# A change to a kernel

A Trainium2 kernel in raw Bass. Each change is traced through the code before it is run; then its result is given, and at the end why.

## The inputs

From the reference program:

~~~python
D_MODEL = 1024
BATCH = 1
SEQ = 256
DEPTH = 1
CTX_LEN = 256
GRID_W = 64
POOL_WINDOWS = (2, 4, 8, 16)
POOL_GROUPS = len(POOL_WINDOWS)
POOL_GROUP_DIM = 128
POOL_WIDTH = POOL_GROUPS * POOL_GROUP_DIM
GLA_HEADS = 4
GLA_DK = D_MODEL // 2
GLA_DV = D_MODEL
GLA_HK = GLA_DK // GLA_HEADS
GLA_HV = GLA_DV // GLA_HEADS
GLA_GATE_RANK = 16
GLA_GATE_NORMALIZER = 16.0
GLA_CHUNK = 64
N_BRANCHES = 2
IN_WIDTHS = (POOL_WIDTH, GLA_DK, GLA_DK, GLA_DV, GLA_DV, N_BRANCHES * D_MODEL, 2 * GLA_GATE_RANK)
IN_SPLITS = tuple(int(s) for s in np.cumsum(IN_WIDTHS)[:-1])
D_IN = int(sum(IN_WIDTHS))
N_GROUPS = 4
EXPERTS_PER_GROUP = 8
N_EXPERTS = N_GROUPS * EXPERTS_PER_GROUP
TOP_K_IN_GROUP = 2
D_EXPERT = D_MODEL // 2
MOD_CHUNKS = 6
EPS = 1e-6
DEPTH_2 = 2
HEAD_DIM = 64
N_MIXERS = 2
MOBA_HEADS = 16
MOBA_BLOCK = 256
MOBA_TOPK = 3
MOBA_Q_CHUNK = 32
DIL_GROUPS = ((128, 1), (512, 4), (2048, 16))
DIL_HEADS_PER_GROUP = 4
DIL_HEADS = DIL_HEADS_PER_GROUP * len(DIL_GROUPS)
def setup_inputs(seed=0):
    out = dict(first_inputs(seed))
    for name, value in second_inputs(seed + 1).items():
        if name != "x":
            out[name + "_2"] = value
    return out
def setup_inputs(seed=0):
    import zlib
    import numpy as np
    out = dict(_drawn_inputs(seed))
    spreads = {}
    factors = {'c_ctx': 3.33,
     'norm1_g': 3.456,
     'gla_a2_f': 3.613,
     'gla_a2_b': 3.747,
     'gla_onorm_g': 6.762,
     'pool_scale': 3.187,
     'router_grp_b': 64.0,
     'router_exp_b': 64.0,
     'norm2_g': 8.0}
    for name, (base, spread) in spreads.items():
        noise = np.random.default_rng([zlib.crc32(name.encode()), seed]).standard_normal(out[name].shape)
        drawn = base * np.exp(spread * noise) if base else spread * noise
        out[name] = jnp.asarray(drawn.astype(out[name].dtype))
    for name, factor in factors.items():
        out[name] = (out[name] * factor).astype(out[name].dtype)
    return out
~~~

## The kernel

This version passes the check below. Parts that the changes do not touch are left out, as marked.

~~~python
import numpy as np
import concourse.bass as bass
from concourse import mybir
from contextlib import ExitStack
P = 128
D = 1024
KT = D // P
T = 256
TT = T // P
CH = 64
NCH = T // CH
NH = 4
HV = 256
DK = NH * P
RANK = 16
POOLG = 4
WINDOWS = (2, 4, 8, 16)
NE, NG, EG = 32, 4, 8
DE = 512
FF = 4096
SLAB = 4096
HD = 64
MOBA_H, DIL_H, DIL_SLOTS = 16, 12, 4
DIL = ((128, 1), (512, 4), (2048, 16))
EPS, LN_EPS = 1e-6, 1e-5
ALPHA = 4.0 ** 0.25
# ... lines 27 to 30 left out
SC_W = 384
# ... lines 32 to 43 left out
        lo = np.clip(t % CH - w // 2, 0, CH)
        hi = np.clip(t % CH + w // 2, 0, CH)
        inside = chunk & (s % CH >= lo) & (s % CH < hi)
        parts[f"pool{g}"] = inside / (hi - lo) - (s == t)
    half = HD // 2
# ... lines 49 to 57 left out
    parts["cos"] = np.tile(np.cos(ang).astype(np.float32).T, (4, 1))
    parts["sin"] = np.tile(np.sin(ang).astype(np.float32).T, (4, 1))
# ... lines 60 to 66 left out
    at, cols, n = {}, [], 0
    for name, a in parts.items():
        a = np.asarray(a, np.float32)
        at[name] = (n, a.shape[1])
# ... lines 71 to 82 left out
CONST_AT, _ = constants()
# ... lines 84 to 92 left out
SETS = ([(h,) for h in range(MOBA_H)], [tuple(j + DIL_SLOTS * g for g in range(3)) for j in range(DIL_SLOTS)])
# ... lines 94 to 100 left out
    order = [("mod", s) for s in range(4)]
# ... lines 102 to 112 left out
def bank_plan():
    order = [("vectors", 0, "V")]
# ... lines 115 to 143 left out
    order += [("rank", 0, "V")]
    order += [("moe", (turn, kind, j), o) for turn in range(TURNS) for kind, j, o in TURN]
    order += [("norm", 3, "A")]
# ... lines 147 to 154 stand in the diff
            if i + 1 < len(sets):
                order += [(f"sc{l}", (i + 1, j), "V") for j in range(len(sets[i]))]
# ... lines 157 to 163 stand in the diff
        order += [("mean", 2 * l + 1, "V"), ("norm", 5 + 2 * l, "A")]
    order += [("out", i, "A") for i in range(4)]
    return order
# ... lines 167 to 176 stand in the diff
    AX = mybir.AxisListType
    ctx = ExitStack()
    with ctx:
        def sem(name):
            return ctx.enter_context(nc.semaphore(name))
        def sb(name, shape):
            return ctx.enter_context(nc.sbuf_tensor(name, shape, F32))
        NC = sum(w for _, w in CONST_AT.values())
        const = sb("const", [P, NC])
        def C(name):
            o, w = CONST_AT[name]
# ... lines 188 to 200 stand in the diff
        RING = 4
        slot = [at(SLAB * i, SLAB) for i in range(RING)]
        xT = at(16 * K1, KT, T)
        hT = at(18 * K1, KT, T)
        sq = at(20 * K1, KT, T)
# ... lines 206 to 237 left out
        ys = at(o_ + 4608, D)
        dslab = [at((30 + 4 * j) * K1, SLAB) for j in range(3)]
        dhid = at(42 * K1, 4, T)
# ... lines 241 to 263 stand in the diff
        lrT = at(36 * K1, 4, T)[0:RANK]
        decay = sb("decay", [P, 2, NH, NCH])
        oss = sb("oss", [P, TT, NH])
# ... lines 267 to 283 left out
        OPENED = 2
        ring = ctx.enter_context(nc.psum_tensor("ring", [P, RB, 512], F32))
        acc = ctx.enter_context(nc.psum_tensor("acc", [P, KT, T], F32))
# ... lines 287 to 289 left out
        masks_in = sem("masks_in")
        landed = [sem(f"slab_landed{i}") for i in range(RING)]
        used = sem("slab_used")
        bank_full = sem("bank_full")
        freed = {"V": sem("bank_freed_by_vector"), "A": sem("bank_freed_by_scalar")}
        d_landed = sem("dense_slabs_landed")
        d_used = sem("dense_expert_used")
        d_full = sem("dense_bank_full")
        d_act = sem("dense_scalar_done")
# ... lines 299 to 305 stand in the diff
        def freed_by(g):
            return freed[OWNER[g]], sum(o == OWNER[g] for o in OWNER[:g + 1])
        def moved(eng, name, i):
            eng.wait_ge(*freed_by(BANK_AT[name, i]))
# ... lines 310 to 314 left out
        def turn_moved(eng, it, kind, j, back=0):
            g = TURN_AT[kind, j]
            o = TURN[g][2]
# ... lines 318 to 323 stand in the diff
            l, i = (0, k) if k < len(SETS[0]) else (1, k - len(SETS[0]))
            return f"pt{l}", (i, len(SETS[l][i]) - 1)
        def slab_freed(n):
            name, s = SLABS[n]
            if name == "moe":
# ... lines 329 to 346 stand in the diff
                bank_use = ({"gla_br": "ygla", "w_o": "mix"}.get(name, name), 2 * s + 1)
            return bank_full, BANK_AT[bank_use] + 1
        def w_in(s):
            return a["w_in"][0][:, 512 * s:512 * s + 512].rearrange("(k p) n -> p k n", p=P)
        def slab_source(name, s):
            if name == "mod":
                return a["w_mod"][0][:, 512 * s:512 * s + 512].rearrange("(k p) n -> p k n", p=P)
            if name == "w_in":
                return w_in(s)
            if name == "pool_br":
                return a["w_pool_br"][0].rearrange("(k p) n -> p k n", p=P)
            if name in ("gla_br", "w_o"):
                w = a["w_gla_br" if name == "gla_br" else "w_o"][0]
                return w[:, 512 * s:512 * s + 512].rearrange("(k p) n -> p k n", p=P)
            l = int(name[-1])
            if name[:-1] == "qkv":
                w = a[("moba", "dil")[l] + "_w_qkv_2"][0]
                return w[:, 512 * s:min(512 * s + 512, w.shape[1])].rearrange("(k p) n -> p k n", p=P)
            if name[:-1] == "proj":
                w = a[("moba", "dil")[l] + "_w_o_2"][0]
                return w[:, 512 * s:512 * s + 512].rearrange("(k p) n -> p k n", p=P)
            if name[:-1] == "ff_in":
                return a["mlp_w_in_2"][l][:, 512 * s:512 * s + 512].rearrange("(k p) n -> p k n", p=P)
            return a["mlp_w_out_2"][l][512 * s:512 * s + 512, :].rearrange("(k p) n -> p k n", p=P)
        def view(n, k, w):
            return slot[n % RING][:, 0:k * w].rearrange("p (k n) -> p k n", k=k)
        block = ctx.enter_context(nc.Block())
        @block.sync
        def _(sp):
# ... lines 376 to 383 left out
            for (name, s), n in SLAB_AT.items():
                if (name, s) == ("qkv0", RING):
                    sp.wait_ge(G["flag_ready"], 1)
                    with sp.If(sp.value_load(flag[0:1, 0:1]) > 0):
                        with sp.Fori(0, NE) as e:
                            sp.wait_ge(d_used, e + 1)
                            for j in range(3):
                                src = expert_source(j, e)
# ... lines 392 to 396 left out
                elif s == RING:
                    with sp.Fori(0, NE // 4 - 1) as it:
                        for j in range(RING, RING + per):
                            what, before = slab_freed(moe0 + j - RING)
                            sp.wait_ge(what, it * len(TURN) + before)
                            src = expert_source(j % 3, it * 4 + j // 3)
# ... lines 403 to 409 left out
        def _(act):
            n_step = [0]
            def link(ins):
                n_step[0] += 1
                ins.then_inc(a_step, 1)
                act.wait_ge(a_step, n_step[0])
            def take(name, i):
                act.wait_ge(bank_full, BANK_AT[name, i] + 1)
                return bank_of(name, i)
# ... lines 419 to 447 left out
            def square(src, k):
                act.activation(sq, src, ACT.Square).then_inc(G["sq_ready"], 1)
# ... lines 450 to 534 left out
            for i in range(4):
                tt, q = divmod(i, 2)
                act.activation(ttok[:, tt, 512 * q:512 * q + 512], take("ttok", i), ACT.Copy).then_inc(freed["A"], 1)
            with act.Fori(0, TURNS) as it:
                def out_of(kind, j, dst, b, func=ACT.Copy):
                    act.wait_ge(bank_full, turn_full(it, kind, j))
# ... lines 541 to 547 left out
            act.wait_ge(G["flag_ready"], 1)
            with act.If(act.value_load(flag[0:1, 0:1]) > 0):
                with act.Fori(0, NE) as e:
                    act.wait_ge(d_full, e * 5 + 1)
                    act.activation(dcomb, d_bank(0)[:, 0:T], ACT.Copy).then_inc(d_act, 1)
# ... lines 553 to 580 stand in the diff
                                   accum_out=ssum[:, k % 2, 1:2]).then_inc(G["exp_ready"], 1)
                exps(0)
# ... lines 583 to 603 stand in the diff
                ins.then_inc(freed["A"], 1)
        NSM = len(SMALLS)
        @block.vector
        def _(dve):
            n_step = [0]
            def link(ins):
                n_step[0] += 1
                ins.then_inc(v_step, 1)
                dve.wait_ge(v_step, n_step[0])
            def take(name, i):
                dve.wait_ge(bank_full, BANK_AT[name, i] + 1)
                return bank_of(name, i)
            dve.memset(scol[:, :, :], 0.0).then_inc(G["scol_zero"], 1)
            dve.memset(oeps[:, 0:1], EPS)
            dve.memset(oeps[:, 1:2], LN_EPS).then_inc(G["eps_ready"], 1)
# ... lines 619 to 621 left out
            def col(name, k, n=1):
                o = COL[name][0] + k
                return cols[:, o:o + n]
# ... lines 625 to 645 left out
            def normed(k, src, dst, scale, shift):
                moved(dve, "norm", k)
                link(dve.reciprocal(std[:, :], std[:, :]))
                link(dve.tensor_tensor(sq, src, std[:, :].unsqueeze(1).to_broadcast([P, KT, T]), ALU.mult))
                for kt in range(KT):
                    if shift is None:
                        ins = dve.tensor_scalar(dst[:, kt, :], sq[:, kt, :], scale(kt), None, ALU.mult)
                    else:
                        ins = dve.tensor_scalar(dst[:, kt, :], sq[:, kt, :], scale(kt), shift(kt), ALU.mult, ALU.add)
                    ins.then_inc(G["h_ready"], 1)
                dve.wait_ge(G["h_ready"], KT * (k + 1))
            normed(0, cT, cT, lambda kt: scale1[:, 1, kt:kt + 1], lambda kt: mod[:, kt, 1:2])
            dve.sem_inc(G["rstd_read"], 1)
# ... lines 659 to 715 left out
                dve.tensor_tensor(v, v, orstd[:, tt, :].unsqueeze(2).to_broadcast([P, NH, HV]), ALU.mult).then_inc(G["on_ready"], 1)
# ... lines 717 to 748 left out
                dve.tensor_tensor(z, z, v, ALU.add).then_inc(G["z_ready"], 1)
# ... lines 750 to 756 left out
            dve.sem_inc(G["resid_ready"], 1)
# ... lines 758 to 773 left out
            dve.tensor_tensor(r4[:, 0, :, :], lgg, bc(r1[:, 0, :], NG), ALU.subtract).then_inc(G["lg_diff"], 1)
# ... lines 775 to 788 left out
            dve.tensor_tensor(r1[:, 5, :], r1[:, 4, :], r1[:, 2, :], ALU.subtract).then_inc(G["lg_diff"], 1)
# ... lines 790 to 817 left out
            dve.tensor_scalar(flag[:, :], n_over[:, 0:1], float(CAP), None, ALU.is_gt).then_inc(G["flag_ready"], 1)
            slot_row = C("slot")
            with dve.Fori(0, TURNS) as it:
# ... lines 821 to 832 left out
                    dve.tensor_copy(dst, b).then_inc(freed["V"], 1)
                out_of("x", 1, xs[:, 4:8, :, :], turn_bank("x", 1).rearrange("p (k j s) -> p k j s", k=4, j=EXPERTS_PER_TURN))
                out_of("w", 1, putT[:, 2:4, :], turn_bank("w", 1).rearrange("p (j t) -> p j t", j=2))
                for j in range(EXPERTS_PER_TURN):
                    out_of("up3", j, h3, turn_bank("up3", j))
                    dve.wait_ge(bank_full, turn_full(it, "t3", j))
                    turn_moved(dve, it, "t1", j)
                    b = turn_bank("t3", j).rearrange("p (k s) -> p k s", k=4)[:, :, 0:SLOTS]
                    dve.tensor_tensor(hidT, s1, b, ALU.mult).then_inc(freed["V"], 1)
                    out_of("down1", j, ys[:, 512:1024], turn_bank("down1", j))
            dve.wait_ge(used, OPENED + NE)
            dve.wait_ge(G["flag_ready"], 1)
            with dve.If(dve.value_load(flag[0:1, 0:1]) > 0):
                dve.sem_inc(d_used, 1)
                with dve.Fori(0, NE) as e:
                    dve.wait_ge(d_used, e + 1)
                    dve.tensor_copy(dcol, over[:, :, bass.ds(e, 1)].to_broadcast([P, TT, P])).then_inc(G["dcol_ready"], 1)
                    for i in range(2):
                        dve.wait_ge(d_act, e * 3 + (2 + i))
                        v = dsilu[:, 2 * i:2 * i + 2, :]
                        dve.tensor_tensor(v, v, dcomb.unsqueeze(1).to_broadcast([P, 2, T]), ALU.mult).then_inc(G["dsilu_scaled"], 1)
                        dve.wait_ge(G["dsilu_scaled"], e * 2 + (i + 1))
                        dve.wait_ge(d_full, e * 5 + (3 + 2 * i))
# ... lines 856 to 888 stand in the diff
                    s_ = sc[:, k % 2, 0:n, :]
                    for j in range(n):
# ... lines 891 to 897 stand in the diff
                    link(dve.tensor_reduce(mx[:, k % 2, 1:2], s_[:, :, P:SC_W], AX.XY, ALU.max))
                    dve.tensor_scalar(mx[:, k % 2, :], mx[:, k % 2, :], -(HD ** -0.5), None, ALU.mult).then_inc(G["max_ready"], 1)
                def probs(i):
                    k = k0 + i
                    n = len(sets[i])
                    s_ = sc[:, k % 2, 0:n, :]
                    dve.wait_ge(G["exp_ready"], k + 1)
# ... lines 905 to 934 stand in the diff
                g = BANK_AT[name, i]
                if g >= RB:
                    pe.wait_ge(*freed_by(g - RB))
                return bank_of(name, i)
            def arrive(name, s, k, w):
                n = SLAB_AT[name, s]
                pe.wait_ge(landed[n % RING], 16 * (n // RING + 1))
                return view(n, k, w)
            def full(ins):
                ins.then_inc(bank_full, 1)
            def done(ins):
                ins.then_inc(used, 1)
            def turn(name, i, src, tt, q):
                b = bank(name, i)
                for j in range(4):
                    kt = 4 * q + j
                    ins = pe.transpose(b[:, j * P:(j + 1) * P], src[:, tt, kt * P:(kt + 1) * P], ident)
                full(ins)
            def fmajor(b, w, x, m0, n, ks=KT):
                for j in range(n):
                    for kt in range(ks):
                        ins = pe.matmul(b[:, j * T:(j + 1) * T], w[:, kt, m0 + j * P:m0 + (j + 1) * P], x[:, kt, :],
                                        start=(kt == 0), stop=(kt == ks - 1))
                return ins
            def tmajor(b, w, x, tt, ks=KT, n=512):
                for kt in range(ks):
                    ins = pe.matmul(b[:, 0:n], x[:, kt, tt * P:(tt + 1) * P], w[:, kt, 0:n], start=(kt == 0), stop=(kt == ks - 1))
                return ins
# ... lines 963 to 972 left out
            def modulate(s):
# ... lines 974 to 977 left out
                for half in range(2):
                    for g in range(4):
                        kt = 4 * half + g
# ... lines 981 to 989 left out
            def norm_sum(name, k, src):
                b = bank(name, k)
                for kt in range(KT):
                    ins = pe.matmul(b[:, 0:T], ones, src[:, kt, :], start=(kt == 0), stop=(kt == KT - 1))
                full(ins)
# ... lines 995 to 1236 left out
            with pe.If(pe.value_load(flag[0:1, 0:1]) > 0):
                with pe.Fori(0, NE) as e:
                    pe.wait_ge(d_landed, e * 48 + 48)
                    pe.wait_ge(G["dcol_ready"], e + 1)
                    w1, w3 = (dslab[j].rearrange("p (k n) -> p k n", k=KT) for j in range(2))
                    w2 = dslab[2].rearrange("p (k n) -> p k n", k=4)
# ... lines 1243 to 1245 left out
                    for i in range(2):
                        if i == 1:
                            pe.wait_ge(d_act, e * 3 + 1)
                        for n, w in ((1 + 2 * i, w1), (2 + 2 * i, w3)):
                            fmajor(d_bank(n), w, hT, 2 * i * P, 2).then_inc(d_full, 1)
                    pe.wait_ge(d_vec, e * 2 + 2)
                    for kt in range(4):
                        for m in range(KT):
# ... lines 1254 to 1286 stand in the diff
                def scores(i):
                    for j, h in enumerate(sets[i]):
                        b = bank(f"sc{l}", (i, j))
                        o = HD * (h % 2)
                        q_, k_ = qk[o:o + HD, h // 2, :], qk[o:o + HD, nt + h // 2, :]
# ... lines 1292 to 1294 left out
                for i in range(len(sets)):
# ... lines 1296 to 1298 left out
                    pe.wait_ge(G["p_ready"], k + 1)
# ... lines 1300 to 1304 left out
                    for j, h in enumerate(sets[i]):
                        moved(pe, f"pt{l}", (i, j))
                        b = bank(f"pv{l}", (i, j))
                        o = HD * (h % 2)
                        hv = slice(h * HD, (h + 1) * HD)
                        pe.matmul(b[o:o + HD, 0:P], vt[:, 0, hv], pT[:, j, 0:P], start=True, stop=True)
# ... lines 1311 to 1344 stand in the diff
                b = bank("out", i)
                for j in range(4):
                    ins = pe.transpose(b[:, j * P:(j + 1) * P], xT[:, 4 * q + j, tt * P:(tt + 1) * P], ident)
# ... lines 1348 to 1365 left out
~~~

## The check

Each version is built for the chip and then run in the instruction-level simulator with its race detector on. The run must end, and the outputs must be finite and agree with the reference within bounds. A version can fail by a data race, a semaphore race, a deadlock, NaN or inf, wrong values, a read of memory that it has not written, or a refusal by the build. The simulator fills memory that was never written with NaN and refuses most reads of bytes that still belong to an earlier tile.

## Change 1, to the kernel above

~~~diff
--- before.py
+++ after.py
@@ -147,8 +147,8 @@
     for l in range(2):
         nt = 8 if l == 0 else 6
         order += [(f"qk{l}", i, "A") for i in range(nt)]
+        order += [(f"val{l}", i, "A") for i in range(4 if l == 0 else 3)]
         order += [(f"rot{l}", i, "V") for i in range(nt)]
-        order += [(f"val{l}", i, "A") for i in range(4)]
         sets = SETS[l]
         order += [(f"sc{l}", (0, j), "V") for j in range(len(sets[0]))]
         for i in range(len(sets)):
@@ -157,7 +157,7 @@
             for j in range(len(sets[i])):
                 order += [(f"pt{l}", (i, j), "A")]
             for j in range(len(sets[i])):
-                order += [(f"pv{l}", (i, j), "A")]
+                order += [(f"pv{l}", (i, j), "V")]
         order += [(f"proj{l}", i, "V") for i in range(4)]
         order += [("mean", 2 * l, "V"), ("norm", 4 + 2 * l, "A")]
         order += [(f"ff{l}", i, "A") for i in range(FF // 256)]
@@ -167,10 +167,14 @@
 SLAB_AT = slab_plan()
 _ORDER = bank_plan()
 SLABS = list(SLAB_AT)
+HALVES = [(name, s, u) for name, s in SLABS[SLAB_AT["qkv0", 0]:] for u in range(1 if (name, s) == ("qkv1", 4) else 2)]
+HALF_AT = {key: n for n, key in enumerate(HALVES)}
+WB = 2
 BANK_AT = {(name, i): n for n, (name, i, _) in enumerate(_ORDER)}
 OWNER = [o for _, _, o in _ORDER]
 def build(nc, a, out):
     F32 = mybir.dt.float32
+    F32R = mybir.dt.float32r
     U32 = mybir.dt.uint32
     ALU = mybir.AluOpType
     ACT = mybir.ActivationFunctionType
@@ -188,13 +192,15 @@
             return const[:, o:o + w]
         ident, ones = C("ident"), C("ones")
         K1 = 1024
-        ARENA = 45 * K1
-        arena = sb("arena", [P, ARENA])
+        ARENA = 44 * K1 + 9 * SC_W
+        arena_at = -(-nc.sbuf_base // 32) * 32
+        slots_mem = sb("slots", [P, 16 * K1])
+        arena = sb("arena", [P, ARENA - 16 * K1])
         def at(o, *dims):
             n = int(np.prod(dims))
             assert o + n <= ARENA
             names = " ".join(f"x{i}" for i in range(len(dims)))
-            v = arena[:, o:o + n]
+            v = slots_mem[:, o:o + n] if o + n <= 16 * K1 else arena[:, o - 16 * K1:o - 16 * K1 + n]
             if len(dims) == 1:
                 return v
             return v.rearrange(f"p ({names}) -> p {names}", **{f"x{i}": d for i, d in enumerate(dims)})
@@ -241,23 +247,40 @@
         dsilu = at(43 * K1, 4, T)
         dcol = at(44 * K1, TT, P)
         dcomb = at(44 * K1 + 256, T)
-        qk_raw = at(22 * K1, 16, T)
-        qk = at(26 * K1, 16, T)
-        vt = at(30 * K1, TT, D)
-        attT = at(32 * K1, KT, T)
-        sc = at(34 * K1, 2, 3, SC_W)
-        pT = at(37 * K1, 3, SC_W)
-        masks = at(39 * K1, 4, SC_W)
-        hff = at(22 * K1, FF // P, T)
-        w_lr = sb("w_lr", [P, KT, 2 * RANK])
-        w_pool = sb("w_pool", [P, POOLG, P])
-        w_rt = sb("w_rt", [P, KT, NG + NE])
+        def split_at(name, o, *dims):
+            t = nc.alloc_sbuf_tensor_at(name, [P, int(np.prod(dims))], F32R, offset=arena_at + 4 * o)
+            names = " ".join(f"x{i}" for i in range(len(dims)))
+            return t[:, :].rearrange(f"p ({names}) -> p {names}", **{f"x{i}": d for i, d in enumerate(dims)})
+        xhi = split_at("xhi", 18 * K1, KT, T)
+        xlo = split_at("xlo", 22 * K1, KT, T)
+        whi = split_at("whi", 24 * K1, WB, SLAB // 2)
+        wlo = split_at("wlo", 28 * K1, WB, SLAB // 2)
+        qk_raw = at(32 * K1, 16, T)
+        qk = at(36 * K1, 16, T)
+        vt = at(40 * K1, TT, D)
+        atthi = split_at("atthi", 42 * K1, KT, T)
+        attlo = split_at("attlo", 32 * K1, KT, T)
+        pT = at(34 * K1, 3, SC_W)
+        sc = at(44 * K1, 2, 3, SC_W)
+        masks = at(44 * K1 + 6 * SC_W, 3, SC_W)
+        hsq = at(44 * K1, 2, 512)
+        hffhi = split_at("hffhi", 32 * K1, FF // P, T)
+        HLO = 16
+        hfflo_a = split_at("hfflo_a", 40 * K1, HLO, T)
+        hfflo_b = split_at("hfflo_b", 20 * K1, 8, T)
+        hfflo_c = split_at("hfflo_c", 45 * K1, 8, T)
+        def hfflo(i, n=1):
+            t, i = (hfflo_a, i) if i < HLO else (hfflo_b, i - HLO) if i < HLO + 8 else (hfflo_c, i - HLO - 8)
+            return t[:, i:i + n, :]
+        w_pool = at(45 * K1, POOLG, P)
+        w_lr = at(45 * K1 + 512, KT, 2 * RANK)
+        w_rt = at(45 * K1 + 768, KT, NG + NE)
         a2 = at(42 * K1, 2, DK)[0:RANK]
         ab = at(43 * K1, 2, DK)[0:1]
         rb = sb("rb", [1, NG + NE])
         rows = sb("rows", [P, 2, P])
         cols = sb("cols", [P, NVEC + NLN])
-        scol = sb("scol", [P, KT, 32])
+        scol = at(45 * K1 + 1056, KT, 32)
         mod = sb("mod", [P, 6 * KT, 2])
         scale1 = sb("scale1", [P, 3, KT])
         std = sb("std", [P, T])
@@ -299,7 +322,7 @@
         d_vec = sem("dense_hidden_ready")
         v_step = sem("vector_step")
         a_step = sem("scalar_step")
-        names = "chosen_ready flag_ready pick_ready put_ready dcol_ready dsilu_scaled ff_ready scol_zero scol_ready sq_ready rstd_read h_ready ez_ready ostd_ready on_ready z_ready resid_ready lg_diff rexp_ready comb_ready rot_ready max_ready exp_ready p_ready out_stored eps_ready".split()
+        names = "whi_ready split_ready xhi_ready xlo_ready acc_out cen_ready atthi_ready chosen_ready flag_ready pick_ready put_ready dcol_ready dsilu_scaled ff_ready scol_zero scol_ready sq_ready rstd_read h_ready ez_ready ostd_ready on_ready z_ready resid_ready lg_diff rexp_ready comb_ready rot_ready max_ready exp_ready p_ready out_stored eps_ready".split()
         G = {n: sem(n) for n in names}
         def bank_of(name, i):
             return ring[:, BANK_AT[name, i] % RB, :]
@@ -318,6 +341,26 @@
             per = sum(x[2] == o for x in TURN)
             before = sum(x == o for x in OWNER[:m0]) - back * per + sum(x[2] == o for x in TURN[:g + 1])
             eng.wait_ge(freed[o], it * per + before)
+        def finished(h):
+            name, s, u = HALVES[h]
+            l, i = int(name[-1]), 2 * s + u
+            if name[:-1] == "ff_out":
+                return used, OPENED + NE + 2 * (FF // 512) * l + i + 1
+            if name[:-1] == "ff_in":
+                name = f"ff{l}"
+            elif name[:-1] == "qkv":
+                nt = 8 if l == 0 else 6
+                name, i = (f"qk{l}", i) if i < nt else (f"val{l}", i - nt)
+            return bank_full, BANK_AT[name, i] + 1
+        def half_of(h):
+            name, s, u = HALVES[h]
+            src = slab_source(name, s)
+            k, w = src.shape[1], src.shape[2]
+            raw = view(SLAB_AT[name, s], k, w)
+            raw = raw[:, 2 * u:2 * u + 2, :] if name[:-1] == "ff_out" else raw[:, :, 256 * u:256 * u + 256]
+            k, w = raw.shape[1], raw.shape[2]
+            hi, lo = (t[:, h % WB, 0:k * w].rearrange("p (k n) -> p k n", k=k) for t in (whi, wlo))
+            return raw, hi, lo
         def d_bank(n):
             return ring[:, n % RB, :]
         def last_pt(k):
@@ -329,18 +372,13 @@
                 e, j = divmod(s, 3)
                 turn, e = divmod(e, EXPERTS_PER_TURN)
                 return bank_full, BANK_AT["moe", (turn, ("up1", "up3", "down1")[j], e)] + 1
-            if name[:-1] == "ff_out":
-                return used, OPENED + NE + (FF // 512) * int(name[-1]) + s + 1
+            if n >= SLAB_AT["qkv0", 0]:
+                return G["split_ready"], max(h for h, (nm, s_, _) in enumerate(HALVES) if (nm, s_) == (name, s)) + 1
             if name == "w_in":
                 bank_use = {0: ("u", 1), 1: ("qT", 1), 2: ("kc", 1), 3: ("v", 3), 4: ("v", 7), 5: ("g", 1), 6: ("g", 3)}.get(s)
                 bank_use = bank_use or ("gate", 2 * (s - 7) + 1)
             elif name == "mod":
                 bank_use = ("mod_rows", s)
-            elif name[:-1] == "qkv":
-                nt = 8 if name[-1] == "0" else 6
-                bank_use = ("qk" + name[-1], 2 * s + 1) if s < nt // 2 else ("val" + name[-1], 3)
-            elif name[:-1] == "ff_in":
-                bank_use = ("ff" + name[-1], 2 * s + 1)
             elif name == "pool_br":
                 bank_use = ("ypool", 3)
             else:
@@ -553,28 +591,50 @@
                     for i in range(2):
                         act.wait_ge(d_full, e * 5 + (2 + 2 * i))
                         act.activation(dsilu[:, 2 * i:2 * i + 2, :], d_bank(1 + 2 * i).rearrange("p (k t) -> p k t", k=2), ACT.Silu).then_inc(d_act, 1)
-            act.wait_ge(G["resid_ready"], 2)
-            square(xT, 3)
+            def split_hi(h):
+                if h >= len(HALVES):
+                    return
+                name, s, _ = HALVES[h]
+                n = SLAB_AT[name, s]
+                act.wait_ge(landed[n % RING], 16 * (n // RING + 1))
+                if h >= WB:
+                    act.wait_ge(*finished(h - WB))
+                raw, hi, _ = half_of(h)
+                act.activation(hi, raw, ACT.Copy).then_inc(G["whi_ready"], 1)
+            def squares(k, ready):
+                for i in range(4):
+                    ready(i)
+                    act.activation(sq[:, 2 * i:2 * i + 2, :], xT[:, 2 * i:2 * i + 2, :], ACT.Square).then_inc(G["sq_ready"], 1)
+            def x_high(k):
+                for i in range(4):
+                    act.wait_ge(G["h_ready"], KT * k + 2 * i + 2)
+                    act.activation(xhi[:, 2 * i:2 * i + 2, :], xT[:, 2 * i:2 * i + 2, :], ACT.Copy).then_inc(G["xhi_ready"], 1)
+            squares(3, lambda i: act.wait_ge(G["acc_out"], i + 1))
+            for h in range(WB):
+                split_hi(h)
             norm_std(3, 0)
-            act.dma_start(masks, a["masks"]).then_inc(masks_in, 16)
-            hq = [0]
+            x_high(3)
             for l in range(2):
-                nt = 8 if l == 0 else 6
+                nt, nv = (8, 4) if l == 0 else (6, 3)
+                h0 = HALF_AT[f"qkv{l}", 0, 0]
+                if l:
+                    act.wait_ge(*finished(HALF_AT["ff_out0", FF // 512 - 1, 1]))
+                act.dma_start(masks[:, 0:(1, 3)[l], :], a["masks"][:, (0, 1)[l]:(1, 4)[l], :]).then_inc(masks_in, 16)
                 for i in range(nt):
-                    ins = act.activation(qk_raw[:, 2 * i:2 * i + 2, :], take(f"qk{l}", i).rearrange("p (k t) -> p k t", k=2), ACT.Copy)
-                    ins.then_inc(freed["A"], 1)
-                for i in range(4):
-                    tt, s = i // 2, i % 2
-                    w = 512 if l == 0 or s == 0 else 256
-                    ins = act.activation(vt[:, tt, 512 * s:512 * s + w], take(f"val{l}", i)[:, 0:w], ACT.Copy)
-                    ins.then_inc(freed["A"], 1)
+                    b = take(f"qk{l}", i).rearrange("p (k t) -> p k t", k=2)
+                    split_hi(h0 + i + WB)
+                    act.activation(qk_raw[:, 2 * i:2 * i + 2, :], b, ACT.Copy).then_inc(freed["A"], 1)
+                for i in range(nv):
+                    b = take(f"val{l}", i).rearrange("p (a n) -> p a n", a=TT)
+                    if i < nv - WB:
+                        split_hi(h0 + nt + i + WB)
+                    act.activation(vt[:, :, 256 * i:256 * i + 256], b, ACT.Copy).then_inc(freed["A"], 1)
                 sets = SETS[l]
-                m0_ = 0 if l == 0 else len(SETS[0])
+                k0 = 0 if l == 0 else len(SETS[0])
                 def exps(i):
-                    k = m0_ + i
+                    k = k0 + i
                     act.wait_ge(G["max_ready"], k + 1)
-                    n = len(sets[i])
-                    s_ = sc[:, k % 2, 0:n, :]
+                    s_ = sc[:, k % 2, 0:len(sets[i]), :]
                     act.activation(s_[:, :, 0:P], s_[:, :, 0:P], ACT.Exp, scale=HD ** -0.5, bias=mx[:, k % 2, 0:1],
                                    accum_out=ssum[:, k % 2, 0:1])
                     act.activation(s_[:, :, P:SC_W], s_[:, :, P:SC_W], ACT.Exp, scale=HD ** -0.5, bias=mx[:, k % 2, 1:2],
@@ -583,21 +643,41 @@
                 for i in range(len(sets)):
                     if i + 1 < len(sets):
                         exps(i + 1)
+                    if i == 0:
+                        for u in range(WB):
+                            split_hi(h0 + nt + nv + u)
                     for j in range(len(sets[i])):
-                        ins = act.activation(pT[:, j, :], take(f"pt{l}", (i, j))[:, 0:SC_W], ACT.Copy)
-                        ins.then_inc(freed["A"], 1)
+                        act.activation(pT[:, j, :], take(f"pt{l}", (i, j))[:, 0:SC_W], ACT.Copy).then_inc(freed["A"], 1)
                     for j, h in enumerate(sets[i]):
                         o = HD * (h % 2)
                         b = take(f"pv{l}", (i, j))
-                        ins = act.activation(attT[o:o + HD, h // 2, :], b[o:o + HD, 0:T], ACT.Copy)
-                        ins.then_inc(freed["A"], 1)
+                        act.activation(atthi[o:o + HD, h // 2, :], b[o:o + HD, 0:T], ACT.Copy).then_inc(G["atthi_ready"], 1)
+                h1_ = h0 + nt + nv
+                for i in range(4 - WB):
+                    split_hi(h1_ + i + WB)
                 for half in range(2):
-                    moved(act, "mean", 2 * l + half)
-                    square(xT, 0)
+                    def centred_ready(i):
+                        if i < 3:
+                            act.wait_ge(G["cen_ready"], 3 * (2 * l + half) + i + 1)
+                        else:
+                            moved(act, "mean", 2 * l + half)
+                    squares(4 + 2 * l + half, centred_ready)
+                    h_next = HALF_AT[f"ff_in{l}", 0, 0] if half == 0 else HALF_AT.get(("qkv1", 0, 0), 0) if l == 0 else len(HALVES)
+                    for u in range(WB):
+                        split_hi(h_next + u)
                     norm_std(4 + 2 * l + half, 1)
-                    for i in range(FF // 256 if half == 0 else 0):
-                        b = take(f"ff{l}", i).rearrange("p (k t) -> p k t", k=2)
-                        act.activation(hff[:, 2 * i:2 * i + 2, :], b, ACT.Relu).then_inc(freed["A"], 1)
+                    if (l, half) != (1, 1):
+                        x_high(4 + 2 * l + half)
+                    if half == 0:
+                        hf = HALF_AT[f"ff_in{l}", 0, 0]
+                        for i in range(FF // 256):
+                            b = take(f"ff{l}", i)
+                            split_hi(hf + i + WB)
+                            if i >= 2:
+                                act.wait_ge(G["ff_ready"], (FF // 256) * l + i - 1)
+                            act.activation(hsq[:, i % 2, :], b, ACT.Relu).then_inc(freed["A"], 1)
+                        for i in range(FF // 256 - WB):
+                            split_hi(hf + FF // 256 + i + WB)
             for i in range(4):
                 tt, q = divmod(i, 2)
                 ins = act.activation(xtok[:, tt, 512 * q:512 * q + 512], take("out", i), ACT.Copy)
@@ -856,33 +936,77 @@
                         b = d_bank(2 + 2 * i).rearrange("p (k t) -> p k t", k=2)
                         dve.tensor_tensor(dhid[:, 2 * i:2 * i + 2, :], v, b, ALU.mult).then_inc(d_vec, 1)
                 dve.wait_ge(d_used, NE + 1)
-            for kt in range(KT):
-                ins = dve.scalar_tensor_tensor(xT[:, kt, :], acc[:, kt, :], mod[:, 5 * KT + kt, 0:1], xT[:, kt, :], ALU.mult, ALU.add)
-            ins.then_inc(G["resid_ready"], 1)
-            dve.wait_ge(G["resid_ready"], 2)
-            normed(3, xT, xT, lambda kt: col("final_norm_g", kt), None)
+            for i in range(4):
+                for kt in (2 * i, 2 * i + 1):
+                    ins = dve.scalar_tensor_tensor(xT[:, kt, :], acc[:, kt, :], mod[:, 5 * KT + kt, 0:1], xT[:, kt, :], ALU.mult, ALU.add)
+                ins.then_inc(G["acc_out"], 1)
+            def split_lo(h):
+                if h >= len(HALVES):
+                    return
+                raw, hi, lo = half_of(h)
+                dve.wait_ge(G["whi_ready"], h + 1)
+                dve.tensor_tensor(lo, raw, hi.bitcast(F32), ALU.subtract).then_inc(G["split_ready"], 1)
+            def normed_pairs(k, scale, shift, split=True):
+                moved(dve, "norm", k)
+                link(dve.reciprocal(std[:, :], std[:, :]))
+                def product(i):
+                    v = slice(2 * i, 2 * i + 2)
+                    dve.tensor_tensor(sq[:, v, :], xT[:, v, :], std[:, :].unsqueeze(1).to_broadcast([P, 2, T]), ALU.mult).then_inc(v_step, 1)
+                    n_step[0] += 1
+                    return n_step[0]
+                def affine(i, step):
+                    dve.wait_ge(v_step, step)
+                    for kt in (2 * i, 2 * i + 1):
+                        if shift is None:
+                            ins = dve.tensor_scalar(xT[:, kt, :], sq[:, kt, :], scale(kt), None, ALU.mult)
+                        else:
+                            ins = dve.tensor_scalar(xT[:, kt, :], sq[:, kt, :], scale(kt), shift(kt), ALU.mult, ALU.add)
+                        ins.then_inc(G["h_ready"], 1)
+                def low(i):
+                    dve.wait_ge(G["xhi_ready"], 4 * (k - 3) + i + 1)
+                    v = slice(2 * i, 2 * i + 2)
+                    dve.tensor_tensor(xlo[:, v, :], xT[:, v, :], xhi[:, v, :].bitcast(F32), ALU.subtract).then_inc(G["xlo_ready"], 1)
+                steps = [product(0), product(1)]
+                for i in range(4):
+                    affine(i, steps[i])
+                    if i + 2 < 4:
+                        steps.append(product(i + 2))
+                    if split and i >= 2:
+                        low(i - 2)
+                if split:
+                    low(2)
+                    low(3)
+                dve.wait_ge(G["h_ready"], KT * (k + 1))
+            for h in range(WB):
+                split_lo(h)
+            normed_pairs(3, lambda kt: col("final_norm_g", kt), None)
             def centred(k):
-                b = take("mean", k)[:, 0:T].unsqueeze(1).to_broadcast([P, KT, T])
-                ins = dve.scalar_tensor_tensor(xT, b, -1.0 / D, xT, ALU.mult, ALU.add)
+                b = take("mean", k)[:, 0:T].unsqueeze(1).to_broadcast([P, 2, T])
+                for i in range(4):
+                    v = xT[:, 2 * i:2 * i + 2, :]
+                    ins = dve.scalar_tensor_tensor(v, b, -1.0 / D, v, ALU.mult, ALU.add)
+                    if i < 3:
+                        ins.then_inc(G["cen_ready"], 1)
                 ins.then_inc(freed["V"], 1)
             for l in range(2):
-                nt = 8 if l == 0 else 6
-                ntile = 2 * nt
-                moved(dve, f"qk{l}", nt - 1)
-                ct = C("cos").unsqueeze(1)
-                st = C("sin").unsqueeze(1)
+                nt, nv = (8, 4) if l == 0 else (6, 3)
+                h0 = HALF_AT[f"qkv{l}", 0, 0]
+                ct, st = (C(n).unsqueeze(1).to_broadcast([P, 2, T]) for n in ("cos", "sin"))
+                for i in range(nt):
+                    split_lo(h0 + i + WB)
+                for i in range(nv - WB):
+                    split_lo(h0 + nt + i + WB)
                 for i in range(nt):
                     b = take(f"rot{l}", i).rearrange("p (k t) -> p k t", k=2)
                     r_, q_ = qk_raw[:, 2 * i:2 * i + 2, :], qk[:, 2 * i:2 * i + 2, :]
-                    dve.tensor_tensor(r_, r_, ct.to_broadcast([P, 2, T]), ALU.mult)
-                    ins = dve.tensor_tensor(q_, b, st.to_broadcast([P, 2, T]), ALU.mult)
+                    dve.tensor_tensor(r_, r_, ct, ALU.mult)
+                    ins = dve.tensor_tensor(q_, b, st, ALU.mult)
                     ins.then_inc(freed["V"], 1)
                     moved(dve, f"rot{l}", i)
                     dve.tensor_tensor(q_, q_, r_, ALU.add).then_inc(G["rot_ready"], 1)
                 sets = SETS[l]
                 k0 = 0 if l == 0 else len(SETS[0])
-                if l == 0:
-                    dve.wait_ge(masks_in, 16)
+                dve.wait_ge(masks_in, 16 * (l + 1))
                 def maxes(i):
                     k = k0 + i
                     n = len(sets[i])
@@ -891,7 +1015,7 @@
                         b = take(f"sc{l}", (i, j))[:, 0:SC_W]
                         if k >= 2 and j == 0:
                             moved(dve, *last_pt(k - 2))
-                        ins = dve.tensor_tensor(s_[:, j, :], b, masks[:, 0 if l == 0 else 1 + j, :], ALU.add)
+                        ins = dve.tensor_tensor(s_[:, j, :], b, masks[:, j, :], ALU.add)
                         ins.then_inc(freed["V"], 1)
                     moved(dve, f"sc{l}", (i, n - 1))
                     dve.tensor_reduce(mx[:, k % 2, 0:1], s_[:, :, 0:P], AX.XY, ALU.max)
@@ -905,30 +1029,60 @@
                     link(dve.reciprocal(rsum[:, k % 2, :], ssum[:, k % 2, :]))
                     dve.tensor_scalar(s_[:, :, 0:P], s_[:, :, 0:P], rsum[:, k % 2, 0:1], None, ALU.mult)
                     dve.tensor_scalar(s_[:, :, P:SC_W], s_[:, :, P:SC_W], rsum[:, k % 2, 1:2], None, ALU.mult).then_inc(G["p_ready"], 1)
+                def outputs(i):
+                    for j, h in enumerate(sets[i]):
+                        o = HD * (h % 2)
+                        b = take(f"pv{l}", (i, j))
+                        dve.wait_ge(G["atthi_ready"], (0 if l == 0 else MOBA_H) + len(sets[0]) * i + j + 1)
+                        v = slice(o, o + HD)
+                        dve.tensor_tensor(attlo[v, h // 2, :], b[v, 0:T], atthi[v, h // 2, :].bitcast(F32), ALU.subtract).then_inc(freed["V"], 1)
                 maxes(0)
                 for i in range(len(sets)):
+                    if i:
+                        outputs(i - 1)
                     if i + 1 < len(sets):
                         maxes(i + 1)
+                    if i == 0:
+                        for u in range(WB):
+                            split_lo(h0 + nt + nv + u)
                     probs(i)
+                outputs(len(sets) - 1)
+                h1_ = h0 + nt + nv
                 for i in range(4):
                     b = take(f"proj{l}", i).rearrange("p (k t) -> p k t", k=2)
+                    if i < 4 - WB:
+                        split_lo(h1_ + i + WB)
                     v = xT[:, 2 * i:2 * i + 2, :]
                     ins = dve.scalar_tensor_tensor(v, v, ALPHA, b, ALU.mult, ALU.add)
                     ins.then_inc(freed["V"], 1)
                 moved(dve, f"proj{l}", 3)
-                dve.sem_inc(G["resid_ready"], 1)
                 centred(2 * l)
-                normed(4 + 2 * l, xT, xT, lambda kt: col("ln_mix_g_2", KT * l + kt), lambda kt: col("ln_mix_b_2", KT * l + kt))
+                hf = HALF_AT[f"ff_in{l}", 0, 0]
+                for u in range(WB):
+                    split_lo(hf + u)
+                normed_pairs(4 + 2 * l, lambda kt: col("ln_mix_g_2", KT * l + kt), lambda kt: col("ln_mix_b_2", KT * l + kt))
                 for i in range(FF // 256):
+                    split_lo(hf + i + WB)
                     moved(dve, f"ff{l}", i)
-                    v = hff[:, 2 * i:2 * i + 2, :]
-                    dve.tensor_tensor(v, v, v, ALU.mult).then_inc(G["ff_ready"], 1)
-                dve.wait_ge(*slab_freed(SLAB_AT[f"ff_out{l}", FF // 512 - 1]))
-                ins = dve.scalar_tensor_tensor(xT, xT, ALPHA, acc[:, :, :], ALU.mult, ALU.add)
-                ins.then_inc(G["resid_ready"], 1)
-                dve.wait_ge(G["resid_ready"], 4 + 2 * l)
+                    v = hsq[:, i % 2, :]
+                    v3 = v.rearrange("p (k t) -> p k t", k=2)
+                    link(dve.tensor_tensor(v, v, v, ALU.mult))
+                    hi = hffhi[:, 2 * i:2 * i + 2, :]
+                    link(dve.tensor_copy(hi, v3))
+                    dve.tensor_tensor(hfflo(2 * i, 2), v3, hi.bitcast(F32), ALU.subtract).then_inc(G["ff_ready"], 1)
+                for i in range(FF // 256 - WB):
+                    split_lo(hf + FF // 256 + i + WB)
+                dve.wait_ge(*finished(HALF_AT[f"ff_out{l}", FF // 512 - 1, 1]))
+                for i in range(4):
+                    v = slice(2 * i, 2 * i + 2)
+                    ins = dve.scalar_tensor_tensor(xT[:, v, :], xT[:, v, :], ALPHA, acc[:, v, :], ALU.mult, ALU.add)
+                    ins.then_inc(G["acc_out"], 1)
+                dve.wait_ge(G["acc_out"], 4 * (l + 2))
                 centred(2 * l + 1)
-                normed(5 + 2 * l, xT, xT, lambda kt: col("ln_mlp_g_2", KT * l + kt), lambda kt: col("ln_mlp_b_2", KT * l + kt))
+                if l == 0:
+                    for u in range(WB):
+                        split_lo(HALF_AT["qkv1", 0, 0] + u)
+                normed_pairs(5 + 2 * l, lambda kt: col("ln_mlp_g_2", KT * l + kt), lambda kt: col("ln_mlp_b_2", KT * l + kt), split=(l == 0))
         @block.tensor
         def _(pe):
             def bank(name, i):
@@ -1254,33 +1408,57 @@
                             ins = pe.matmul(acc[:, m, :], w2[:, kt, m * P:(m + 1) * P], dhid[:, kt, :], start=False, stop=True,
                                             skip_group_check=True)
                     ins.then_inc(d_used, 1)
-            pe.wait_ge(G["sq_ready"], 4)
-            norm_sum("norm", 3, sq)
+            def sum_pairs(name, k, src, ready):
+                b = bank(name, k)
+                for kt in range(KT):
+                    if kt % 2 == 0:
+                        ready(kt // 2)
+                    ins = pe.matmul(b[:, 0:T], ones, src[:, kt, :], start=(kt == 0), stop=(kt == KT - 1))
+                full(ins)
+            def squares_ready(k):
+                return lambda i: pe.wait_ge(G["sq_ready"], 3 + 4 * (k - 3) + i + 1)
+            def x_ready(k):
+                return lambda kt: pe.wait_ge(G["xlo_ready"], 4 * (k - 3) + kt // 2 + 1)
+            def three(o, whi_, wlo_, xhi_, xlo_, first, last):
+                pe.matmul(o, whi_, xhi_, start=first, stop=False)
+                pe.matmul(o, whi_, xlo_, start=False, stop=False)
+                return pe.matmul(o, wlo_, xhi_, start=False, stop=last)
+            def weights(h):
+                pe.wait_ge(G["split_ready"], h + 1)
+                return half_of(h)[1:]
+            def f_half(b, h, hi, lo, ks=KT, ready=None):
+                wh, wl = weights(h)
+                for j in range(2):
+                    for kt in range(ks):
+                        if ready and j == 0 and kt % 2 == 0:
+                            ready(kt)
+                        m = slice(j * P, (j + 1) * P)
+                        ins = three(b[:, j * T:(j + 1) * T], wh[:, kt, m], wl[:, kt, m], hi[:, kt, :], lo[:, kt, :], kt == 0, kt == ks - 1)
+                full(ins)
+            sum_pairs("norm", 3, sq, squares_ready(3))
             for l in range(2):
-                nt = 8 if l == 0 else 6
-                heads = MOBA_H if l == 0 else DIL_H
-                pe.wait_ge(G["h_ready"], (4 + 2 * l) * KT)
-                tile_at = 0
-                for s in range(nt // 2):
-                    w = arrive(f"qkv{l}", s, KT, 512)
-                    for i in range(2):
-                        ins = fmajor(bank(f"qk{l}", 2 * s + i), w, xT, 2 * i * P, 2)
-                        full(ins)
+                nt, nv = (8, 4) if l == 0 else (6, 3)
+                h0 = HALF_AT[f"qkv{l}", 0, 0]
+                for i in range(nt):
+                    f_half(bank(f"qk{l}", i), h0 + i, xhi, xlo, ready=x_ready(3 + 2 * l) if i == 0 else None)
+                for i in range(nv):
+                    wh, wl = weights(h0 + nt + i)
+                    b = bank(f"val{l}", i)
+                    for tt in range(TT):
+                        t_ = slice(tt * P, (tt + 1) * P)
+                        for kt in range(KT):
+                            o = b[:, tt * 256:tt * 256 + 256]
+                            pe.matmul(o, xhi[:, kt, t_], wh[:, kt, :], start=(kt == 0), stop=False)
+                            pe.matmul(o, xhi[:, kt, t_], wl[:, kt, :], start=False, stop=False)
+                            ins = pe.matmul(o, xlo[:, kt, t_], wh[:, kt, :], start=False, stop=(kt == KT - 1))
+                    full(ins)
                 moved(pe, f"qk{l}", nt - 1)
                 for i in range(nt):
                     b = bank(f"rot{l}", i)
                     for j in range(2):
                         ins = pe.matmul(b[:, j * T:(j + 1) * T], C("rot"), qk_raw[:, 2 * i + j, :], start=True, stop=True)
                     full(ins)
-                vs = nt // 2
-                w2 = 512 if l == 0 else 256
-                wa = arrive(f"qkv{l}", vs, KT, 512)
-                wb = arrive(f"qkv{l}", vs + 1, KT, w2)
-                for tt in range(TT):
-                    full(tmajor(bank(f"val{l}", 2 * tt), wa, xT, tt))
-                    ins = tmajor(bank(f"val{l}", 2 * tt + 1), wb, xT, tt, n=w2)
-                    full(ins)
-                moved(pe, f"val{l}", 3)
+                moved(pe, f"val{l}", nv - 1)
                 pe.wait_ge(G["rot_ready"], nt if l == 0 else 8 + nt)
                 sets = SETS[l]
                 k0 = 0 if l == 0 else len(SETS[0])
@@ -1311,34 +1489,30 @@
                         pe.matmul(b[o:o + HD, P:T], vt[:, 0, hv], pT[:, j, P:2 * P], start=True, stop=False)
                         full(pe.matmul(b[o:o + HD, P:T], vt[:, 1, hv], pT[:, j, 2 * P:3 * P], start=False, stop=True))
                 moved(pe, f"pv{l}", (len(sets) - 1, len(sets[-1]) - 1))
-                ks = heads * HD // P
-                for s in range(2):
-                    w = arrive(f"proj{l}", s, ks, 512)
-                    for i in range(2):
-                        ins = fmajor(bank(f"proj{l}", 2 * s + i), w, attT, 2 * i * P, 2, ks=ks)
-                        full(ins)
-                pe.wait_ge(G["resid_ready"], 3 + 2 * l)
-                norm_sum("mean", 2 * l, xT)
-                pe.wait_ge(G["sq_ready"], 5 + 2 * l)
-                norm_sum("norm", 4 + 2 * l, sq)
-                pe.wait_ge(G["h_ready"], (5 + 2 * l) * KT)
-                for s in range(FF // 512):
-                    w = arrive(f"ff_in{l}", s, KT, 512)
-                    for i in range(2):
-                        ins = fmajor(bank(f"ff{l}", 2 * s + i), w, xT, 2 * i * P, 2)
-                        full(ins)
-                for s in range(FF // 512):
-                    w = arrive(f"ff_out{l}", s, 4, D)
-                    pe.wait_ge(G["ff_ready"], (FF // 256) * l + 2 * s + 2)
-                    for kt in range(4):
+                ks = (MOBA_H, DIL_H)[l] * HD // P
+                h1_ = h0 + nt + nv
+                for i in range(4):
+                    f_half(bank(f"proj{l}", i), h1_ + i, atthi, attlo, ks=ks)
+                sum_pairs("mean", 2 * l, xT, lambda i: moved(pe, f"proj{l}", i))
+                sum_pairs("norm", 4 + 2 * l, sq, squares_ready(4 + 2 * l))
+                hf = HALF_AT[f"ff_in{l}", 0, 0]
+                for i in range(FF // 256):
+                    f_half(bank(f"ff{l}", i), hf + i, xhi, xlo, ready=x_ready(4 + 2 * l) if i == 0 else None)
+                ho = HALF_AT[f"ff_out{l}", 0, 0]
+                for i in range(FF // 256):
+                    wh, wl = weights(ho + i)
+                    pe.wait_ge(G["ff_ready"], (FF // 256) * l + i + 1)
+                    for k in range(2):
+                        kt = 2 * i + k
+                        hi, lo = hffhi[:, kt, :], hfflo(kt)[:, 0, :]
                         for m in range(KT):
-                            ins = pe.matmul(acc[:, m, :], w[:, kt, m * P:(m + 1) * P], hff[:, 4 * s + kt, :],
-                                            start=(s == 0 and kt == 0 and m % 2 == 0), stop=(s == FF // 512 - 1 and kt == 3), skip_group_check=True)
+                            o, c = acc[:, m, :], slice(m * P, (m + 1) * P)
+                            pe.matmul(o, wh[:, k, c], hi, start=(kt == 0 and m % 2 == 0), stop=False, skip_group_check=True)
+                            pe.matmul(o, wh[:, k, c], lo, start=False, stop=False, skip_group_check=True)
+                            ins = pe.matmul(o, wl[:, k, c], hi, start=False, stop=(kt == FF // P - 1), skip_group_check=True)
                     done(ins)
-                pe.wait_ge(G["resid_ready"], 4 + 2 * l)
-                norm_sum("mean", 2 * l + 1, xT)
-                pe.wait_ge(G["sq_ready"], 6 + 2 * l)
-                norm_sum("norm", 5 + 2 * l, sq)
+                sum_pairs("mean", 2 * l + 1, xT, lambda i: pe.wait_ge(G["acc_out"], 4 * (l + 1) + i + 1))
+                sum_pairs("norm", 5 + 2 * l, sq, squares_ready(5 + 2 * l))
             pe.wait_ge(G["h_ready"], 8 * KT)
             for i in range(4):
                 tt, q = divmod(i, 2)
~~~

### Trace

1. Hunks in order.
- Bank plan: `val{l}` moves before `rot{l}` with 4 or 3 banks; `pv{l}` becomes "V".
- `HALVES`, `HALF_AT`, `WB = 2` and `F32R` are added.
- The arena becomes `slots` plus `arena`, with F32R tensors placed by offset. `w_pool`, `w_lr`, `w_rt` and `scol` move into it.
- Semaphores are added. `finished` and `half_of` are new, and `slab_freed` uses `split_ready`.
- Scalar: `split_hi`, `squares`, `x_high`, `atthi` and `hsq`.
- Vector: `split_lo`, `normed_pairs`, `outputs`, and a split of the squared hidden layer.
- Tensor: three-product matmuls and `sum_pairs`.

2. Does the address map overlap live data? In fp32 words, ARENA is 45056+3456 = 48512.
- `xhi` is 18K–20K, `sq` 20K–22K, `xlo` 22K–24K, `whi` 24K–28K, `wlo` 28K–32K.
- `qk_raw` is 32K–36K, `qk` 36K–40K, `vt` 40K–42K, `atthi` 42K–44K, `sc` 45056–47360, `masks` 47360–48512.
- `attlo` (32K–34K) and `pT` (from 34K) reuse `qk_raw`. Its last reads are the rotation matmuls and the vector add counted by `rot_ready`. The tensor engine waits on that before scores, so it precedes any `pt` or `pv`.
- `hffhi` (32K–40K) and `hfflo_a` (40K–44K) cover attention data that projection has consumed before any ff bank fills.
- `hfflo_b` is exactly `sq`. It is written after the affines read `sq`, and the next `squares` waits `cen_ready`, after ff_out.
- `hfflo_c` (46080–48128) overlaps `masks`. Scalar waits `finished(HALF_AT["ff_out0", FF // 512 - 1, 1])` before reloading the masks.

No live overlap remains.

3. Do the moved small tensors collide? `w_pool` ends at 46592, `w_lr` at 46848, `w_rt` at 47136 and `scol` at 47392. The last 32 words of `scol` meet `masks`. The mask DMA is issued after `norm_std(3, 0)`, long after modulation used `scol`. The hidden loads keep the same names. Storage grows by 48512−46080 = 2432 words, less 1312 words of moved tensors: 4480 B per partition. The constant width is left out, so no total can be formed.

4. Do the half counts agree with the banks? qkv0 is 3072 wide, giving 12 halves = 8 qk + 4 val. qkv1 is 2304 wide, giving 9 = 6+3, with the one-half exception on slab 4. Each half is at most 8·256 or 2·1024 = 2048 words, the size of a `whi` slot. `ff_out` now has 16 `done` increments per layer, and `finished` counts 16 per layer.

5. Are `split_hi` and `split_lo` called once each in the same order? For layer 0: 0,1; then 2..9 in the qk loop; 10,11 in val (i<2); 12,13 at i==0 of attention; 14,15 in proj; ff_in 16,17; 18..33 in ff; 34..47 in ff_out; then qkv1's 48,49. Vector follows the same list. For layer 1, val runs i<1 and the last calls return beyond `len(HALVES)`. So `whi_ready >= h+1` and `split_ready >= h+1` name the intended half.

6. Can a slot be overwritten early? `split_hi(h)` waits `finished(h - WB)`: the tensor engine has completed the half in that slot. `split_lo` waits `whi_ready`, which carries that order to `wlo`. The DMA into a raw slot waits `split_ready`, following vector's read and, through `whi_ready`, scalar's read. Halves 0 and 1 have no such wait, but scalar has just passed `acc_out` 4. That follows vector's wait for `used >= OPENED + NE` and, on the dense path, `d_used`. The slots close.

7. Does the bank release order fit? Vector runs sc0, sc1, pv0, sc2, pv1; `bank_plan` gives sc0, then sc1, pt0, pv0, then sc2. Scalar releases qk, val, pt and matches. The tensor engine also does val before rot.

8. Is there a cycle in attention? At i=1 vector does `outputs(0)` before `maxes(2)`. pv0 needs pt0, and that needs `probs(0)`, already issued. Scalar's `exps(2)` comes after its trip 0 wrote `atthi`, so `outputs(0)` is served. The split at i==0 on scalar follows `exps(1)`, which needs `maxes(1)`; vector's split follows that. No cycle. In proj, `split_hi(14)` needs proj 0 full, whose weights are ready.

9. Do scalar and vector collide on the pv bank? Vector waits `atthi_ready`: i+1 for layer 0, 16+3i+j+1 for layer 1, so scalar's read is complete. Only vector increments freed for pv, so the tensor reuse is behind both. The Trainium skill's PSUM page treats overlapping two-engine reads on one bank and quadrant as a collision; here they are serialized.

10. Do the norm counters line up? `h_ready` is 24 before k=3; `x_high` waits 8k+2i+2. `xhi_ready` and `xlo_ready` count 4(k−3)+i+1 for k=3..6, matching `x_ready(3+2l)` and `x_ready(4+2l)`. `sq_ready` starts from three old squares, and `squares_ready` adds 3. `cen_ready` gains three per centring, the fourth pair being covered by `moved(act, "mean", ...)`. `acc_out` is 4 after the residual, 8 and 12 after ff. The `product` steps share `v_step` with `link`; `affine` waits its own step.

11. Removed waits. `moved(dve, f"qk{l}", nt - 1)` protected `qk_raw`; `take(f"rot{l}", i)` follows a tensor wait on the same release, so order is transitive. The `resid_ready` waits are replaced by `moved(pe, f"proj{l}", i)` and `acc_out`. The removed `h_ready` waits before qkv and ff become the `xlo_ready` waits, all four passed on the first bank.

12. Is `hsq` safe? Trip i≥2 waits `ff_ready` 16l+i−1, which vector's third operation of trip i−2 supplies. The square and the copy are linked before their results are read.

13. Are the accumulation groups sound? The PSUM page says a start clears the whole bank's bits on the quadrants that the matmul writes. In `f_half` the first column half finishes all products before the second starts. In `acc`, the even m starts at kt 0 and the odd m then overwrites with clear bits, each followed by accumulation. Sound.

14. Are F32R operands legal? Both factors of each new product are F32R, each written by a Copy or subtract with an F32R output. Vector reads the high part through `bitcast(F32)`. Keeping three products drops only low×low, so values should hold. Partition starts 0 and 64 match across the operands of `outputs`.

15. Weighing: no order is found open. The riskiest access is the two-slot `whi`/`wlo` reuse, closed by `act.wait_ge(*finished(h - WB))`. What remains is the unformed space total and whether the builder accepts overlaid tensors at an assumed contiguous `arena_at`. The forecast is a pass.

Verdict before the run: it passes the check (chance of passing: 75 in 100).

### Result

The version passed the check.

## Why change 1 passed

A near version deadlocked:

~~~text
DeadlockException: Deadlock detected!
simulate(): machine quiescent with 52 timeline(s) still parked — deadlock:
  core 0 I-2055: parked on SemWait { wait: SyncWait { sync_type: semaphore, id: 119, ant_name: Some("whi_ready"), wait_mode: sem_ge_imm, wait_value: Some(11), wait_reg: None }, receive_overhead_ns: 7 }
  core 0 I-270: parked on SemWait { wait: SyncWait { sync_type: semaphore, id: 120, ant_name: Some("split_ready"), wait_mode: sem_ge_imm, wait_value: Some(12), wait_reg: None }, receive_overhead_ns: 0 }
[cut]
~~~

From that version to this one:

~~~diff
--- before.py
+++ after.py
@@ -148,6 +148,6 @@
         nt = 8 if l == 0 else 6
         order += [(f"qk{l}", i, "A") for i in range(nt)]
+        order += [(f"val{l}", i, "A") for i in range(4 if l == 0 else 3)]
         order += [(f"rot{l}", i, "V") for i in range(nt)]
-        order += [(f"val{l}", i, "A") for i in range(4 if l == 0 else 3)]
         sets = SETS[l]
         order += [(f"sc{l}", (0, j), "V") for j in range(len(sets[0]))]
~~~

`bank_full` is one count, and `take` waits for `BANK_AT[name, i] + 1`, so the plan must list banks in the order in which the tensor engine fills them. That rule comes from the code. The tensor block fills `qk`, then `val`, then `rot`; the moved line puts `val` in that place.

In the near version `rot0` stood before `val0`. With B the first `qk0` bank, scalar's `take("val0", 0)` waited for B+17. The tensor engine could not fill `rot0` until it had passed the four `val0` banks. It could give at most B+10, since `val0` 2 needs half 10 split. It likely stopped earlier: `acc` takes 8 KiB of PSUM's 16 KiB per partition, so the ring has at most four banks and `val0` 0 reuses a `rot0` bank not yet filled.

Scalar calls `split_hi(10)` only after that `take`. Vector's `split_lo(10)` waits for `whi_ready` 11, which is the first parked wait. `split_ready` 12 is likely the sync queue's wait to refill the slot of halves 10 and 11. The message names no engines.

The trace in hindsight. Step 7 decided it: plan order against fill order, ending "The tensor engine also does val before rot." It is brief and does not run the count: swapped, scalar would wait for B+17 against at most B+10.

Recounted and agreeing: ARENA 48512, growth 4480 B, halves 12 and 9, split order up to 49, `acc_out` 4, 8 and 12, `h_ready` 24 before norm 3.

Step 15 ranks the `whi`/`wlo` reuse first; the near fault lay in bank order instead. Its two doubts, the space total and the overlaid tensors, rested on left-out lines and builder behaviour; the pass settles both for the build and simulator only. Not run on a chip.

To carry over. Where one counter numbers ring banks from a plan, and a change reorders the fills, compare the plan with the filling engine's issue order entry by entry, and compute the first `take` whose value depends on a later fill.
